# A change to a kernel

A Trainium2 kernel in Tile. Each change is traced through the code before it is run; then its result is given, and at the end why.

## The inputs

From the reference program:

~~~python
D_MODEL = 1024
BATCH = 1
SEQ = 512
DEPTH = 2
CHUNK = 64
LEFT_CHUNKS = 8
BAND = (LEFT_CHUNKS + 1) * CHUNK
HEAD_DIM = 64
N_HEADS_A = 8
N_HEADS_C = 8
WIDTH_A = N_HEADS_A * HEAD_DIM
WIDTH_C = N_HEADS_C * HEAD_DIM
POOL_WINDOWS = (2, 4, 8, 16)
N_POOL_GROUPS = 4
POOL_GROUP_DIM = 128
WIDTH_B = N_POOL_GROUPS * POOL_GROUP_DIM
REL_CLIP = 128
N_REL = 2 * REL_CLIP + 1
N_BRANCHES = 3
D_FF = 2816
Q_BLOCK = 128
N_MOD = 9
EPS = 1e-6
NEG_INF = -1e30
SPLIT_SIZES = (WIDTH_A, WIDTH_A, WIDTH_A, WIDTH_B, WIDTH_C, WIDTH_C, WIDTH_C, N_HEADS_C, N_BRANCHES * D_MODEL)
D_IN = sum(SPLIT_SIZES)
SPLIT_POINTS = tuple(int(p) for p in np.cumsum(SPLIT_SIZES)[:-1])
kernel_name = "hybrid_chunk_causal_encoder"
_drawn_inputs = setup_inputs
def setup_inputs(seed: int = 0) -> dict:
    key = jax.random.key(seed)
    ks = jax.random.split(key, 18)
    nrm = lambda k, shape, s: jax.random.normal(k, shape, jnp.float32) * s
    return {
        "x": nrm(ks[0], (BATCH, SEQ, D_MODEL), 1.0),
        "c": nrm(ks[1], (BATCH, D_MODEL), 1.0),
        "w_ada": nrm(ks[2], (DEPTH, D_MODEL, N_MOD * D_MODEL), 0.5 * D_MODEL ** -0.5),
        "b_ada": nrm(ks[3], (DEPTH, N_MOD * D_MODEL), 0.02),
        "norm_gain": 1.0 + nrm(ks[4], (DEPTH, 3, D_MODEL), 0.05),
        "ffn_w_gate": nrm(ks[5], (DEPTH, 2, D_MODEL, D_FF), D_MODEL ** -0.5),
        "ffn_w_up": nrm(ks[6], (DEPTH, 2, D_MODEL, D_FF), D_MODEL ** -0.5),
        "ffn_w_down": nrm(ks[7], (DEPTH, 2, D_FF, D_MODEL), D_FF ** -0.5),
        "w_in": nrm(ks[8], (DEPTH, D_MODEL, D_IN), D_MODEL ** -0.5),
        "qk_gain": 1.0 + nrm(ks[9], (DEPTH, 4, HEAD_DIM), 0.05),
        "rel_bias": nrm(ks[10], (DEPTH, N_HEADS_A, N_REL), 0.5),
        "forget_bias": 1.0 + 3.0 * jax.random.uniform(ks[11], (DEPTH, N_HEADS_C), jnp.float32),
        "w_pool": nrm(ks[12], (DEPTH, N_POOL_GROUPS, POOL_GROUP_DIM, POOL_GROUP_DIM), POOL_GROUP_DIM ** -0.5),
        "pool_scale": 1.0 + nrm(ks[13], (DEPTH, WIDTH_B), 0.05),
        "w_branch": nrm(ks[14], (DEPTH, N_BRANCHES, WIDTH_A, D_MODEL), WIDTH_A ** -0.5),
        "w_out": nrm(ks[15], (DEPTH, D_MODEL, D_MODEL), D_MODEL ** -0.5),
    }
def setup_inputs(seed=0):
    import zlib
    import numpy as np
    out = dict(_drawn_inputs(seed))
    spreads = {}
    factors = {'norm_gain': 2.765, 'qk_gain': 8.0, 'rel_bias': 4.331, 'pool_scale': 5.154}
    for name, (base, spread) in spreads.items():
        noise = np.random.default_rng([zlib.crc32(name.encode()), seed]).standard_normal(out[name].shape)
        drawn = base * np.exp(spread * noise) if base else spread * noise
        out[name] = __import__('jax').numpy.asarray(drawn.astype(out[name].dtype))
    for name, factor in factors.items():
        out[name] = (out[name] * factor).astype(out[name].dtype)
    return out
~~~

## The kernel

This version passes the check below. Parts that the changes do not touch are left out, as marked.

~~~python
import contextlib
import numpy as np
import concourse.bass as bass
import concourse.tile as tile
from concourse import mybir
from concourse.masks import make_identity
F32 = mybir.dt.float32
F32R = mybir.dt.float32r
I32 = mybir.dt.int32
AF = mybir.ActivationFunctionType
ALU = mybir.AluOpType
AX = mybir.AxisListType
P = 128
T = 512
D = 1024
KD = D // P
FF = 2816
KF = FF // P
L = 2
H = 8
HD = 64
NT = T // P
EPS = 1e-6
NEG = -1e30
BIG = 3.0e38
WINDOWS = (2, 4, 8, 16)
FVOFF = (0, 128, 384, 768)
FVLEN = 1280
def encoder_kernel(tc, xT, c, w_ada, b_ada, gains, w_gate, w_up, w_down, w_qkv, w_f, w_ubg,
# ... lines 30 to 32 left out
    def open_pool(**kw):
        p = tc.tile_pool(**kw)
        pools.append(p)
        return p.__enter__()
    cp = open_pool(name="consts", bufs=1)
    sb = open_pool(name="sb", bufs=1)
# ... lines 39 to 42 left out
    NB, NRAW = 17, 2
    def nm(s):
        uid[0] += 1
        return f"{s}_{uid[0]}"
    def st(shape, dt, tag, bufs):
        return sb.tile(shape, dt, tag=tag, bufs=bufs, name=nm(tag))
    WIDE, ENTRY, NARROW = 0, 8, 16
    def duo(shape, tag="w", place=WIDE):
        if tag == "ptb":
            st([P, 8], F32, "pad", 1)
            t, place = st([P, 4 * T], F32R, tag, 2), 0
            st([P, 16], F32, "pad2", 1)
        else:
            t = st([P, 4 * T + 64], F32R, tag, 3)
        n = int(np.prod(shape))
        parts = []
        for base in (0, 2 * T):
            v = t[:, base + place:base + place + n]
            if len(shape) == 2:
                v = v.rearrange("p (a b) -> p a b", a=shape[0])
            elif len(shape) == 3:
                v = v.rearrange("p (a b c) -> p a b c", a=shape[0], b=shape[1])
            parts.append(v)
        return parts
    def acc(shape=(P, T)):
        return ps.tile(list(shape), F32, tag="acc", bufs=4, name=nm("acc"))
    def mmt(shape=(P, T)):
        return ps.tile(list(shape), F32, tag="mm", bufs=4, name=nm("mm"))
    def blk(tag, dt=F32R):
        bufs = {"xv": 4, "v2": 4, "b": NB}[tag]
        return st([P, 2, T], dt, tag, bufs)
    def t1(cols=T):
        return st([P, cols], F32, "t1", 2)
    def t2(cols=T):
        return st([P, cols], F32, "t2", 3)
# ... lines 78 to 80 left out
    class Task:
        def __init__(self, due, fn, group=None):
            self.due, self.fn, self.group = due, fn, group
        def run(self):
            fn, self.fn = self.fn, None
            if fn is not None:
                fn()
    def later(delay, fn, group=None):
        t = Task(pe[0] + delay, fn, group)
        tasks.append(t)
        return t
    def poll(everything=False, group=None):
        if polling[0]:
            return
        polling[0] = True
        while True:
            ready = [t for t in tasks if t.fn is None or everything or t.due <= pe[0]
                     or (group is not None and t.group == group)]
            if not ready:
                break
            t = min(ready, key=lambda z: z.due)
            tasks.remove(t)
            t.run()
        polling[0] = False
    def triple(o, lh, ll, rh, rl, start, stop):
        poll()
        mm(o, lh, rh, start=start, stop=False)
        mm(o, lh, rl, start=False, stop=False)
        mm(o, ll, rh, start=False, stop=stop)
        pe[0] += 3.0 * max(o.shape[-1], 256) / T
    def add_product(o, lefts, rights, start):
        for k, ((lh, ll), (rh, rl)) in enumerate(zip(lefts, rights)):
            poll()
            mm(o, lh, rh, start=start and k == 0, stop=False, skip_group_check=True)
            mm(o, lh, rl, start=False, stop=False, skip_group_check=True)
            mm(o, ll, rh, start=False, stop=k == 3, skip_group_check=True)
            pe[0] += 3.0 * HALF / T
    ident = cp.tile([P, P], F32, name="ident")
    make_identity(nc, ident)
    ones = cp.tile([P, P], F32, name="ones")
    nc.vector.memset(ones, 1.0)
    silc = [st([P, D], F32, "b", NB)]
    sil_dram = dr.tile([1, D], F32, name="sil_dram")
# ... lines 124 to 142 left out
    badac = cp.tile([P, L, 9, KD], F32, name="badac")
    nc.sync.dma_start(badac, b_ada)
    gainc = cp.tile([P, L, 3, KD], F32, name="gainc")
    nc.sync.dma_start(gainc, gains)
    qkgc = cp.tile([P, L, 4], F32, name="qkgc")
    psc = cp.tile([P, L, 4], F32, name="psc")
    fbc = cp.tile([H, L], F32, name="fbc")
    icnt = cp.tile([P, 4, 16], F32, name="icnt")
    qg8 = cp.tile([P, L, 4], F32, name="qg8")
    def late_inputs():
        for tile_, src in ((qkgc, qk_gain), (psc, pool_scale), (fbc, fbias), (icnt, inv_cnt)):
            nc.sync.dma_start(tile_, src)
        nc.sync.dma_start(sil_dram, crow)
        nc.vector.tensor_scalar(qg8, qkgc, HD ** -0.5, None, op0=ALU.mult)
    hhi = cp.tile([P, KD, T], F32R, name="hhi")
    hlo = cp.tile([P, KD, T], F32R, name="hlo")
    x_dram = dr.tile([4, P, 2 * T], F32, name="x_dram")
    fv_dram = [dr.tile([H, FVLEN], F32, name=f"fv_dram{l}") for l in range(L)]
    last = {}
    @contextlib.contextmanager
    def after(what):
        if what in last:
            with tc.issue_after(last[what]):
                yield
        else:
            yield
    modc, apre = badac, gainc
    def mod_step(l, j, d, tag="raw"):
        raw = st([P, D], F32, tag, {"v2": 4, "raw": NRAW, "b": NB}[tag])
        with after("dma"):
            nc.sync.dma_start(raw, w_ada[l, j, d])
        dot = lambda: mod_dot(raw, l, j, d)
        return dot() if in_start[0] else dot
    def mod_dot(raw, l, j, d):
        m = modc[:, l, j, d:d + 1]
        with after("norm"):
# ... lines 179 to 194 left out
    mod_tag = ["v2"]
    loaded = []
    def mod_pop(behind=1):
        mod_flush(behind)
        if mod_ptr[0] < len(mod_queue):
            loaded.append(mod_step(*mod_queue[mod_ptr[0]], mod_tag[0]))
            mod_ptr[0] += 1
    def mod_due(l, j, count):
        return min(len(mod_queue), (l * 9 + j) * 8 + count - 16)
    def mod_flush(behind=0):
        while len(loaded) > behind:
            loaded.pop(0)()
    def mod_need(l, j, count=KD):
        due = mod_due(l, j, count)
        while mod_ptr[0] < due:
            mod_pop(2)
        while mod_ptr[0] - len(loaded) < due:
            loaded.pop(0)()
    MOD_RATE = [1.0]
    in_ffn = [True]
# ... lines 215 to 217 left out
    def behind(engine):
        if engine in gate:
            with tc.issue_after(gate[engine]):
                yield
        else:
            yield
    def side_work(side=True):
        mod_flush()
        if quiet[0] > 0:
            quiet[0] -= 1
            if quiet[0] == 0:
                gate.clear()
        elif side and in_ffn[0] and mod_tag[0] != "raw":
            mod_credit[0] += MOD_RATE[0]
            while mod_credit[0] >= 1.0:
                mod_credit[0] -= 1.0
                mod_pop()
    def wchunk(src, shape, side=True, spare=None, lo_eng=None, place=WIDE):
        lo_eng = lo_eng or nc.vector
        side_work(side)
        raw = st([P] + list(shape), F32, *(("b", NB) if spare else ("raw", NRAW)))
# ... lines 239 to 255 left out
        for _ in range(3):
# ... lines 257 to 265 left out
    def rsqrt(v, n):
        return list(rsqrt_steps(v, n))[-1]
    def xd(d):
        return x_blocks[d // 2][:, d % 2, :]
    HALF = T // 2
    class Norm:
        def __init__(self, l, s, xtag):
            self.l, self.s, self.xtag = l, s, xtag
            self.ssum = st([P, T], F32, "ssum", 1)
            self.xa = [None] * 4
            self.work = [None, None]
            self.state = [0, 0]
            self.pieces = [[], []]
        def sq(self, d, hs):
# ... lines 280 to 295 left out
            nc.scalar.activation(self.xa[d // 2][:, d % 2, cols], x, AF.Identity, scale=apre[:, self.l, self.s, d:d + 1])
        def front(self, hs, bank):
            if self.state[hs] > 0:
                return
            self.state[hs] = 1
            w = self.work[hs]
            pv = bank((P, 2))
            for t in range(2):
                mm(pv[:, t:t + 1], w[:, t * P:(t + 1) * P], ones[:, 0:1], start=True, stop=True)
            v = st([P, 2], F32, "nt_v", 2)
            nc.vector.tensor_scalar(v, pv, 1.0 / D, EPS, op0=ALU.mult, op1=ALU.add)
            r = rsqrt(v, 2)
            for t in range(2):
                nc.vector.tensor_scalar(w[:, HALF + t * P:HALF + (t + 1) * P], ident, r[:, t:t + 1], None, op0=ALU.mult)
        def back(self, hs, bank):
            self.back_start(hs, bank)
            while self.pieces[hs]:
                self.pieces[hs].pop(0)()
        def back_start(self, hs, bank):
# ... lines 315 to 322 left out
            def piece(d):
                b = modc[:, self.l, 3 * self.s, d:d + 1]
                t = self.xa[d // 2][:, d % 2, cols]
                nc.vector.tensor_tensor(t, rb, t, op=ALU.mult)
                hi = hhi[:, d, cols]
                a_ins = nc.scalar.activation(hi, t, AF.Identity, bias=b)
                v_ins = nc.vector.scalar_tensor_tensor(hlo[:, d, cols], t, b, hi.bitcast(F32),
                                                       op0=ALU.add, op1=ALU.subtract)
                gate["scalar"], gate["vector"] = a_ins.ins, v_ins.ins
                last["norm"] = v_ins.ins
            self.pieces[hs] = [lambda d=d: piece(d) for d in range(KD)]
            for d in range(KD):
                later(STEP * d, lambda d=d: self.pieces[hs].pop(0)() if len(self.pieces[hs]) == KD - d else None)
    def split_to(hi, lo, src):
        nc.scalar.copy(hi, src)
        nc.vector.tensor_tensor(lo, src, hi.bitcast(F32), op=ALU.subtract)
    def k_outer(chunk_src, nch, lhs_rhs, before_last=None):
        if before_last is None:
            parts, nheld = [(None, slice(0, T), [acc() for _ in range(4)])], 2
        else:
            parts = [(hs, slice(hs * HALF, (hs + 1) * HALF), [b((P, HALF)) for _ in range(4)])
                     for hs, b in enumerate((mmt, acc))]
            nheld = 3
        def go(part, j, chunks):
            _, cols, accs = part
            for c, hi, lo in chunks:
                for kk in range(2):
                    a, b, x, y = lhs_rhs(hi[:, kk, :], lo[:, kk, :], 2 * c + kk, j)
                    triple(accs[j], a, b, x[:, cols], y[:, cols], start=(c == 0 and kk == 0),
                           stop=(c == nch - 1 and kk == 1))
        held = []
# ... lines 354 to 368 left out
        for part in parts:
            for j in range(4):
                go(part, j, held[:-2])
            for j in range(4):
                go(part, j, held[-2:])
                yield j, part[0], part[2][j]
    def residual_tail(d, hs, acc_j, gate, nxt):
        cols = slice(0, T) if hs is None else slice(hs * HALF, (hs + 1) * HALF)
        x = xd(d)[:, cols]
        nc.vector.scalar_tensor_tensor(x, acc_j, gate, x, op0=ALU.mult, op1=ALU.add)
        if nxt is not None:
            nxt.norm.sq(d, hs)
            if d == KD - 1 and hs == 0:
                later(FRONT, lambda: nxt.norm.front(0, mmt))
                later(BACK, lambda: nxt.norm.back_start(0, mmt))
    FRONT, BACK, FRONT1, BACK1 = 8, 24, 16, 28
    FRONT2, BACK2 = 16, 28
    STEP = 3
    T_FIRST, T_STEP = 40, 16
    T_FIRST1, T_STEP1 = 8, 7
    FIRST, SECOND = slice(0, HALF), slice(HALF, T)
    def minus(o, a, b):
        nc.vector.tensor_tensor(o, a, b, op=ALU.subtract)
    class Blocks:
        def __init__(self, xa=None, bias=None):
            self.xa, self.bias = xa, bias
            self.full, self.parts = [None] * 4, [None] * 4
            steps = ((self.h, 0), (self.h, 2), (self.t1_t3, 0), (self.split, 0), (self.t2_t4, 0), (self.split, 2))
            self.todo = [lambda fn=fn, i=i + m: fn(i) for m in range(2) for fn, i in steps]
        def schedule(self, start, step):
            count = len(self.todo)
            for i in range(count):
                later(start + step * i, lambda i=i: self.todo.pop(0)() if len(self.todo) == count - i else None)
        def finish(self):
            while self.todo:
                self.todo.pop(0)()
        def h(self, q):
            if self.xa is None:
                self.full[q] = blk("v2", F32)
                k = slice(2 * q, 2 * q + 2)
                nc.vector.tensor_tensor(self.full[q], hhi[:, k, :].bitcast(F32), hlo[:, k, :].bitcast(F32), op=ALU.add)
            else:
                self.full[q] = self.xa[q]
                for a in range(2):
                    t = self.full[q][:, a, :]
                    nc.scalar.activation(t, t, AF.Identity, bias=self.bias[:, 2 * q + a:2 * q + a + 1])
        def t1_t3(self, m):
            b1, b2 = self.full[m], self.full[m + 2]
            minus(b1[:, :, FIRST], b1[:, :, SECOND], b1[:, :, FIRST])
            minus(b1[:, :, SECOND], b2[:, :, SECOND], b1[:, :, SECOND])
        def t2_t4(self, m):
            b1, b2 = self.full[m], self.full[m + 2]
            minus(b2[:, :, SECOND], b2[:, :, SECOND], b1[:, :, FIRST])
            minus(b2[:, :, FIRST], b2[:, :, FIRST], b2[:, :, SECOND])
        def split(self, q):
            self.parts[q] = blk("b"), blk("b")
            split_to(*self.parts[q], self.full[q])
        def operand(self, name):
            if name[0] == "B":
                k0 = 4 * (int(name[1]) - 1)
                cols = (FIRST, SECOND)[int(name[2]) - 1]
                return [(hhi[:, k0 + k, cols], hlo[:, k0 + k, cols]) for k in range(4)]
            q0, cols = {"T1": (0, FIRST), "T3": (0, SECOND), "T4": (2, FIRST), "T2": (2, SECOND)}[name]
            return [tuple(part[:, k % 2, cols] for part in self.parts[q0 + k // 2]) for k in range(4)]
    class Seven:
        def __init__(self, srcs, place):
            top, low = srcs
            self.place = place
            self.u = st([P, 2, 4, P], F32, "raw", NRAW)
            self.v = st([P, 2, 4, P], F32, "v2", 4)
            for tile_, parts in ((self.u, (low[:, :4], top[:, :4])), (self.v, (low[:, 4:], top[:, 4:]))):
                side_work()
                for i, part in enumerate(parts):
                    last["dma"] = nc.sync.dma_start(tile_[:, i], part).ins
        def put(self, name, pair, src):
            setattr(self, name, pair)
            act_(lambda: nc.scalar.copy(pair[0], src))
            vec_(lambda: nc.vector.tensor_tensor(pair[1], src, pair[0].bitcast(F32), op=ALU.subtract))
        def s1(self):
            vec_(lambda: nc.vector.tensor_tensor(self.u[:, 0], self.u[:, 0], self.v[:, 0], op=ALU.add))
        def a11(self):
            self.put("a", duo((4, P), "w", self.place), self.u[:, 1])
        def s234(self):
            vec_(lambda: nc.vector.tensor_tensor(self.u[:, 1], self.u[:, 0], self.u[:, 1], op=ALU.subtract))
            self.s34 = st([P, 2, 4, P], F32, "pta", 1)
            s2 = self.u[:, 1].unsqueeze(1).to_broadcast([P, 2, 4, P])
            vec_(lambda: nc.vector.tensor_tensor(self.s34, self.v, s2, op=ALU.subtract))
        def pair12(self):
            self.put("p12", duo((2, 4, P), "ptb"), self.u)
        def second(self):
            self.put("b", duo((2, 4, P), "w", self.place), self.v)
        def pair34(self):
            self.put("p34", duo((2, 4, P), "ptb"), self.s34)
        def prepare(self):
            for step in (self.s1, self.a11, self.s234, self.pair12, self.second, self.pair34):
                step()
        def left(self, name):
            if name == "A11":
                return [(self.a[0][:, k], self.a[1][:, k]) for k in range(4)]
            pair, i = {"A22": (self.b, 0), "A12": (self.b, 1), "S1": (self.p12, 0), "S2": (self.p12, 1),
                       "S3": (self.p34, 0), "S4": (self.p34, 1)}[name]
            return [(pair[0][:, i, k], pair[1][:, i, k]) for k in range(4)]
    order = {}
    def in_order(engine, fn):
        if engine in order:
            with tc.issue_after(order[engine]):
                order[engine] = fn().ins
        else:
            order[engine] = fn().ins
    act_ = lambda fn: in_order("act", fn)
    vec_ = lambda fn: in_order("vec", fn)
    def stretch(pairs, blocks, acts):
        srcs = [s for pair in pairs for s in pair]
        order.clear()
        todo = [Seven(srcs[n], ENTRY if n == 0 else NARROW) for n in range(2)]
        todo[0].prepare()
        tens = lambda o, a, b, op: vec_(lambda: nc.vector.tensor_tensor(o, a, b, op=op))
        snap = lambda o, src: act_(lambda: nc.scalar.copy(o, src))
        def use(up, half, part, silu, product):
            cols = slice(half * HALF, (half + 1) * HALF)
            if up:
                tens(product[:, cols], part, silu[:, cols], ALU.mult)
            else:
                act_(lambda: nc.scalar.activation(silu[:, cols], part, AF.Silu))
        def high(pr):
            a = blk("b")
            acts.append(a)
            snap(a[:, 0, :], pr)
            return a, pr
        def low(a, pr):
            tens(a[:, 1, :], pr, a[:, 0, :].bitcast(F32), ALU.subtract)
        before = None
        for n in range(len(srcs)):
            up = n % 2
            now = todo.pop(0)
            nxt = todo[0] if todo else None
            if n + 2 < len(srcs):
                todo.append(Seven(srcs[n + 2], NARROW))
            x, y, w = [(mmt if up else acc)((P, HALF)) for _ in range(3)]
            c = st([P, 3, HALF], F32, "v2", 4)
# ... lines 509 to 552 left out
    def apply(parts, func, **kw):
        o = t1(T)
        n = T // len(parts)
        for i, p in enumerate(parts):
            nc.scalar.activation(o[:, i * n:(i + 1) * n], p, func, **kw)
        return o
    class Ffn:
        def __init__(self, l, s):
            self.l, self.s, self.ms = l, s, 2 * s
            self.norm = self.early = None
        def gate_up(self, which, n, **kw):
            return wchunk((w_gate, w_up)[which][self.l, self.s, n], (KD, P), **kw)
        def prefetch(self, xtag):
            mod_need(self.l, 3 * self.ms + 1)
            self.norm = Norm(self.l, self.ms, xtag)
        def prefetch_weights(self):
            self.pre = [self.gate_up(0, 0, spare="ptb"), self.gate_up(1, 0, spare="ptb"), self.gate_up(0, 1, spare="b")]
        def unit(self, o, w, cols=slice(0, T), ks=range(KD)):
            for k in ks:
                triple(o[:, cols], w[0][:, k, :], w[1][:, k, :], hhi[:, k, cols], hlo[:, k, cols],
                       k == 0, k == KD - 1)
        def act(self, n, pg, pu, sg=None):
            if sg is None:
                sg = apply([pg], AF.Silu)
            pr = t2(T)
            parts = pu if isinstance(pu, list) else [pu]
            m = T // len(parts)
            for i, p in enumerate(parts):
                cols = slice(i * m, (i + 1) * m)
                nc.vector.tensor_tensor(pr[:, cols], p, sg[:, cols], op=ALU.mult)
            a = blk("b")
            split_to(a[:, 0, :], a[:, 1, :], pr)
            return a
        def run(self, nxt):
            l, s, ms = self.l, self.s, self.ms
            in_ffn[0] = True
            mod_tag[0] = "v2"
            parts = ((0, 6), (6, 8), (14, 8))
            for part, (f0, nf) in enumerate(parts):
# ... lines 592 to 638 left out
                for c0 in (0, T):
                    def src(c):
                        r0 = (f0 + 2 * c) * P
                        return w_down[l, s, r0:r0 + 2 * P, c0:c0 + T].rearrange("(k p) c -> p k c", p=P)
                    def ops(hi, lo, kt, j):
                        return (hi[:, j * P:(j + 1) * P], lo[:, j * P:(j + 1) * P],
                                acts[kt][:, 0, :], acts[kt][:, 1, :])
# ... lines 646 to 702 left out
            def product(d, w):
                for n in range(3):
                    for which in range(2):
                        i = 3 * which + n
                        triple(pgs[n][which], w[0][:, i, :], w[1][:, i, :], hhi[:, d, :], hlo[:, d, :],
                               d == 0, d == KD - 1)
# ... lines 709 to 719 left out
    def qkv_chunk(l, col, c, **kw):
        return wchunk(w_qkv[l, 2 * c * P:(2 * c + 2) * P, col * T:(col + 1) * T]
                      .rearrange("(k p) c -> p k c", p=P), (2, T), **kw)
    def proj(l, col, evac, pre=None, norm=None):
        accs = [acc() for _ in range(NT)]
        def three(t, k, hi, lo):
            tk = slice(t * P, (t + 1) * P)
            triple2(accs[t], hhi[:, k, tk], hlo[:, k, tk], hi, lo, k == 0, k == KD - 1)
# ... lines 728 to 753 left out
        held = [(c, *qkv_chunk(l, col, c)) for c in (2, 3)]
# ... lines 755 to 760 left out
    def triple2(o, lh, ll, rh, rl, start, stop):
        triple(o, lh, ll, rh, rl, start, stop)
    def proj_v(l, col, tag, res):
        vt = [None] * NT
        def evac(t, a):
            b = st([P, H, 2, HD], F32R, tag, 4)
            a3 = a.rearrange("p (h d) -> p h d", h=H)
            for odd in range(2):
                hi, lo = b[:, odd::2, odd, :], b[:, odd::2, 1 - odd, :]
                split_to(hi, lo, a3[:, odd::2, :])
            vt[t] = b
        yield from proj(l, col, evac)
        res.extend(vt)
    def proj_qk(l, col, gcol, is_q, res, pre=None, norm=None):
        lows = []
        qs = []
        def evac(t, a):
            if t == 0:
                qs.extend((st([P, NT, T], F32, "ptb", 2), st([P, NT, H], F32, "qss", 1)))
            qn, ss = qs
            nc.scalar.copy(qn[:, t, :], a)
            sq = t2(T)
            nc.scalar.activation(sq, a, AF.Square)
            nc.vector.tensor_reduce(ss[:, t, :], sq.rearrange("p (h d) -> p h d", h=H), axis=AX.X, op=ALU.add)
        yield from proj(l, col, evac, pre, norm)
        qn, ss = qs
        norm_of = {}
        def first():
            v = st([P, NT * H], F32, "nt_v32", 2)
            nc.vector.tensor_scalar(v, ss.rearrange("p t h -> p (t h)"), 1.0 / HD, EPS, op0=ALU.mult, op1=ALU.add)
            norm_of["steps"] = rsqrt_steps(v, NT * H)
            next(norm_of["steps"])
        def step():
            norm_of["r"] = next(norm_of["steps"])
        def scale(t):
            q3 = qn[:, t, :].rearrange("p (h d) -> p h d", h=H)
            r = norm_of["r"][:, t * H:(t + 1) * H].unsqueeze(2).to_broadcast([P, H, HD])
            nc.vector.tensor_tensor(q3, q3, r, op=ALU.mult)
# ... lines 799 to 819 left out
        todo = [first, step, step, step] + [lambda t=t: scale(t) for t in range(NT)]
# ... lines 821 to 824 left out
        def ready(p):
            if len(todo) >= 4 - p:
                if heads[0] < (Q_GATE if is_q else K_GATE)[p]:
                    later(8, lambda: ready(p))
                else:
                    while len(todo) >= 4 - p:
                        todo.pop(0)()
# ... lines 832 to 835 left out
    TURN = 52
    PACE = 5
    Q_GATE, K_GATE = (2, 3, 4, 5), (6, 7, 8, 9)
    def finish_turns(upto=3):
        for todo in turns:
            while len(todo) >= 4 - upto:
                todo.pop(0)()
    def forget(l):
        raw = st([P, KD, H], F32, "yl", 1)
# ... lines 845 to 874 left out
    def causal(dg):
        nc.gpsimd.affine_select(dg, dg, pattern=[[-1, P]], base=0, channel_multiplier=1,
                                compare_op=ALU.is_ge, fill=NEG)
    def strip_a(l, h):
        s = st([P, 768], F32, "strip", 2)
        nc.sync.dma_start(s[:, :T], rel[l, h])
        yield
        nc.gpsimd.memset(s[0:64, T - 64:T], NEG)
        r = [s[:, T - (i + 1) * P:T] for i in range(NT)]
        yield r
        yield r
        yield r
    def strip_c(l, h):
# ... lines 888 to 898 left out
        yield r + [z]
    def attention(qs, ks, vs, strip, ys, filler, budget, group):
        open_pt = {}
        def logits(h, i, strips):
# ... lines 903 to 922 left out
        def turn(h, i, pr):
# ... lines 924 to 937 left out
            if c == 1:
                later(LAG_V, lambda: weigh(h, half, pt), group)
        def weigh(h, half, pt):
            p, off = divmod(h, 2)
            rows = slice(off * HD, off * HD + HD)
# ... lines 943 to 957 left out
            nc.scalar.copy(y[rows, 0, cols], yl[rows, :])
            nc.gpsimd.tensor_tensor(y[rows, 1, cols], yl[rows, :], y[rows, 0, cols].bitcast(F32), op=ALU.subtract)
            pe[0] += 1.0 * nj
        ahead = strip(0)
        next(ahead)
        for h in range(H):
# ... lines 964 to 966 left out
            for i in range(NT):
# ... lines 968 to 973 left out
                if i == NT - 1:
                    heads[0] += 1
                poll()
                goal = pe[0] + budget
                while filler is not None and pe[0] < goal:
                    if next(filler, "end") == "end":
                        filler = None
                poll()
        if filler is not None:
            for _ in filler:
                pass
    LAG_T, LAG_V = 30, 14
    def pool_in(l, g):
        hi, lo = wchunk(w_ubg[l, g], (KD, P))
        pu = acc()
        for k in range(KD):
            triple(pu, hi[:, k, :], lo[:, k, :], hhi[:, k, :], hlo[:, k, :], k == 0, k == KD - 1)
        u = st([P, T + 16], F32, "b", NB)
        nc.gpsimd.memset(u[:, :16], 0.0)
        nc.scalar.copy(u[:, 16:], pu)
        return u
    def pool_front(l, g, u):
        w = WINDOWS[g]
        cur = u
        step = 1
        while step < w:
            nx = st([P, T + 16], F32, "strip", 2)
            nc.gpsimd.memset(nx[:, :16], 0.0)
            nc.vector.tensor_tensor(nx[:, 16:], cur[:, 16:], cur[:, 16 - step:T + 16 - step], op=ALU.add)
            cur = nx
            step *= 2
        hd = st([P, 16], F32, "hd", 1)
        nc.vector.tensor_tensor(hd, cur[:, 16:32], icnt[:, g, :], op=ALU.mult)
        df = st([P, T], F32, "ssum", 1)
        nc.vector.scalar_tensor_tensor(df[:, 16:], cur[:, 32:], 1.0 / w, u[:, 32:], op0=ALU.mult, op1=ALU.subtract)
        nc.vector.tensor_tensor(df[:, :16], hd, u[:, 16:32], op=ALU.subtract)
        b = st([P, 2, T], F32R, "ptb", 2)
        split_to(b[:, 0, :], b[:, 1, :], df)
        return b
    def pool_back(l, g, b, wp, ys):
        py = acc()
        triple(py, wp[0][:, g, :], wp[1][:, g, :], b[:, 0, :], b[:, 1, :], True, True)
        y = blk("b")
        sc = psc[:, l, g:g + 1]
        nc.scalar.activation(y[:, 0, :], py, AF.Identity, scale=sc)
        nc.vector.scalar_tensor_tensor(y[:, 1, :], py, sc, y[:, 0, :].bitcast(F32), op0=ALU.mult, op1=ALU.subtract)
        ys.append(y)
    def wpool_load(l):
        raw = st([P, 4, P], F32, "t1", 2)
        nc.sync.dma_start(raw, w_pool[l].rearrange("g c e -> c g e"))
        w = st([P, 2, 4, P], F32R, "pta", 1)
        split_to(w[:, 0], w[:, 1], raw)
        return w[:, 0], w[:, 1]
    def merge_units(l, n, ys, put):
        wb = [None]
        gates = {}
        def gate_of(d):
            if d % 2 == 0:
                wb[0] = wchunk(w_branch[l, n, d:d + 2].rearrange("a p k c -> p a k c"), (2, 4, P))
            gh, gl = wchunk(w_ubg[l, 4 + n * KD + d], (KD, P))
            pg = gates[d] = acc()
            for k in range(KD):
                triple(pg, gh[:, k, :], gl[:, k, :], hhi[:, k, :], hlo[:, k, :], k == 0, k == KD - 1)
                yield
        for d in range(KD):
            if d not in gates:
                yield from gate_of(d)
            if n == 0 and d == 0:
                yield from gate_of(1)
            pg = gates[d]
            bh, bl = wb[0]
            th = t1(T)
            nc.scalar.activation(th, pg, AF.Tanh, scale=0.5)
            pb = acc()
            if n == 0 and d == 0:
                poll(group="a")
            for k in range(4):
                triple(pb, bh[:, d % 2, k, :], bl[:, d % 2, k, :], ys[k][:, 0, :], ys[k][:, 1, :], k == 0, k == 3)
                yield
            put(d, pb, th)
    def drain(*gens):
        for it in gens:
            for _ in it:
                pass
    class Mixer:
        def __init__(self, l):
            self.l = l
        def prefetch(self, xtag):
            mod_need(self.l, 4)
            self.norm = Norm(self.l, 1, xtag)
        def prefetch_weights(self):
            self.pre = [qkv_chunk(self.l, 0, c, spare=t) for c, t in enumerate(("ptb", "ptb", "b"))]
        def run(self, nxt):
            l = self.l
            in_ffn[0] = False
            for b in range(4):
                nc.gpsimd.dma_start(x_dram[b], x_blocks[b].rearrange("p a t -> p (a t)"))
            g = qkgc[:, l, :]
            g8 = qg8[:, l, :]
            qa, ka, va, qc, kc, vc = [], [], [], [], [], []
            ya, yb, yc = [], [], []
            drain(proj_qk(l, 0, g8[:, 0:1], True, qa, self.pre, self.norm),
                  proj_qk(l, 1, g[:, 1:2], False, ka), forget(l),
                  proj_v(l, 2, "xv", va))
            finish_turns()
            turns.clear()
            heads[0] = 0
            def fill_a():
                yield from proj_qk(l, 3, g8[:, 2:3], True, qc)
                yield from proj_qk(l, 4, g[:, 3:4], False, kc)
                yield from proj_v(l, 5, "v2", vc)
            attention(qa, ka, va, lambda h: strip_a(l, h), ya, fill_a(), FILL_A, "a")
            m = []
            def put_a(d, pb, th):
                if d % 2 == 0:
                    m.append(blk("xv", F32))
                nc.vector.scalar_tensor_tensor(m[d // 2][:, d % 2, :], th, 1.0, pb, op0=ALU.add, op1=ALU.mult)
            def put_c(d, pb, th):
                md = m[d // 2][:, d % 2, :]
                tmp = t2(T)
                nc.vector.scalar_tensor_tensor(tmp, th, 1.0, pb, op0=ALU.add, op1=ALU.mult)
                nc.gpsimd.tensor_tensor(md, md, tmp, op=ALU.add)
            mh = []
            def put_b(d, pb, th):
                put_c(d, pb, th)
                b = blk("v2" if d < 4 else "b")
                split_to(b[:, 0, :], b[:, 1, :], m[d // 2][:, d % 2, :])
                mh.append(b)
            ubs = {}
            def fill_c():
                yield from merge_units(l, 0, ya, put_a)
            attention(qc, kc, vc, lambda h: strip_c(l, h), yc, fill_c(), FILL_C, "c")
            finish_turns()
            turns.clear()
            poll(True)
            silc[0] = st([P, D], F32, "b", NB)
            nc.sync.dma_start(silc[0], sil_dram.broadcast_to([P, D]))
            wp = wpool_load(l)
            mc = merge_units(l, 2, yc, put_c)
            us = []
            def pooled(gi):
                b = pool_front(l, gi, us[gi])
                later(30, lambda: pool_back(l, gi, b, wp, yb))
            for gi in range(4):
                us.append(pool_in(l, gi))
                later(28, lambda gi=gi: pooled(gi))
            in_ffn[0], mod_tag[0], MOD_RATE[0] = True, "b", 1.2
            drain(mc)
            poll(True)
            mb = merge_units(l, 1, yb, put_b)
            drain(mb)
            in_ffn[0], mod_tag[0] = False, "raw"
            for b in range(4):
                xb = blk("xv", F32)
                nc.sync.dma_start(xb, x_dram[b].rearrange("p (a t) -> p a t", a=2))
                x_blocks[b] = xb
            mod_need(l, 5)
            for c0 in (0, T):
                def src(c):
                    return w_out[l, 2 * c * P:(2 * c + 2) * P, c0:c0 + T].rearrange("(k p) c -> p k c", p=P)
                def ops(hi, lo, kt, j):
                    return (hi[:, j * P:(j + 1) * P], lo[:, j * P:(j + 1) * P], mh[kt][:, 0, :], mh[kt][:, 1, :])
                if c0 == 0:
                    nxt.prefetch("b")
                for j, hs, o in k_outer(src, 4, ops, nxt.prefetch_weights if c0 else None):
                    d = c0 // P + j
                    residual_tail(d, hs, o, modc[:, l, 5, d:d + 1], nxt)
    FILL_A, FILL_C = 9.0, 9.0
    phases = []
    for l in range(L):
        phases += [Ffn(l, 0), Mixer(l), Ffn(l, 1)]
    for i, ph in enumerate(phases):
        ph.run(phases[i + 1] if i + 1 < len(phases) else None)
    poll(True)
    for p in reversed(pools):
        p.__exit__(None, None, None)
_NAMES = ["xT", "c", "w_ada", "b_ada", "gains", "w_gate", "w_up", "w_down", "w_qkv", "w_f", "w_ubg",
          "qk_gain", "rel", "fbias", "w_pool", "pool_scale", "w_branch", "w_out", "inv_cnt", "w_first"]
def _layout(i):
    a = {k: np.asarray(v) for k, v in i.items()}
# ... lines 1154 to 1158 left out
    r["gains"] = a["norm_gain"].reshape(L, 3, KD, P).transpose(3, 0, 1, 2)
    tiles = lambda w: w.reshape(w.shape[:-2] + (KD, P, w.shape[-1] // P, P))
    r["w_gate"] = tiles(a["ffn_w_gate"]).transpose(0, 1, 4, 3, 2, 5)
    r["w_up"] = tiles(a["ffn_w_up"]).transpose(0, 1, 4, 3, 2, 5)
    r["w_down"] = a["ffn_w_down"]
    w = a["w_in"]
# ... lines 1165 to 1167 left out
    r["w_ubg"] = tiles(ubg).transpose(0, 3, 2, 1, 4)
# ... lines 1169 to 1178 left out
    first = [a[n][0, 0, :, :3 * P] for n in ("ffn_w_gate", "ffn_w_up")]
    r["w_first"] = np.concatenate(first, axis=1).reshape(KD, P, 6, P)
    return [np.ascontiguousarray(r[n]) for n in _NAMES]
def kernel(**inputs):
# ... lines 1183 to 1188 left out
    for name, a in zip(_NAMES, _layout(inputs)):
        arrays[f"in_{name}_dram"] = a
        args.append(nc.dram_tensor(f"in_{name}_dram", a.shape, _mybir.dt.from_np(a.dtype), kind="ExternalInput").ap())
    args.append(nc.dram_tensor("out_0_dram", (P, KD, T), _mybir.dt.from_np(np.dtype("float32")),
# ... lines 1193 to 1199 left out
~~~

## The check

Each version is built for the chip and then run in the instruction-level simulator with its race detector on. The run must end, and the outputs must be finite and agree with the reference within bounds. A version can fail by a data race, a semaphore race, a deadlock, NaN or inf, wrong values, a read of memory that it has not written, or a refusal by the build. The simulator fills memory that was never written with NaN and refuses most reads of bytes that still belong to an earlier tile. Tile gives a tile its slot at its first write; tiles of one tag take their slots in the order in which the code first writes them, while other ready work may be reordered; a deadlock over slots is found when the kernel is built.

## Change 1, to the kernel above

~~~diff
--- before.py
+++ after.py
@@ -431,11 +431,11 @@
             q0, cols = {"T1": (0, FIRST), "T3": (0, SECOND), "T4": (2, FIRST), "T2": (2, SECOND)}[name]
             return [tuple(part[:, k % 2, cols] for part in self.parts[q0 + k // 2]) for k in range(4)]
     class Seven:
-        def __init__(self, srcs, place):
+        def __init__(self, srcs, place, vtag="v2", stag="pta"):
             top, low = srcs
-            self.place = place
+            self.place, self.stag = place, stag
             self.u = st([P, 2, 4, P], F32, "raw", NRAW)
-            self.v = st([P, 2, 4, P], F32, "v2", 4)
+            self.v = st([P, 2, 4, P], F32, vtag, {"v2": 4, "b": NB}[vtag])
             for tile_, parts in ((self.u, (low[:, :4], top[:, :4])), (self.v, (low[:, 4:], top[:, 4:]))):
                 side_work()
                 for i, part in enumerate(parts):
@@ -450,7 +450,7 @@
             self.put("a", duo((4, P), "w", self.place), self.u[:, 1])
         def s234(self):
             vec_(lambda: nc.vector.tensor_tensor(self.u[:, 1], self.u[:, 0], self.u[:, 1], op=ALU.subtract))
-            self.s34 = st([P, 2, 4, P], F32, "pta", 1)
+            self.s34 = st([P, 2, 4, P], F32, self.stag, {"v2": 4, "pta": 1}[self.stag])
             s2 = self.u[:, 1].unsqueeze(1).to_broadcast([P, 2, 4, P])
             vec_(lambda: nc.vector.tensor_tensor(self.s34, self.v, s2, op=ALU.subtract))
         def pair12(self):
@@ -999,24 +999,28 @@
         while step < w:
             nx = st([P, T + 16], F32, "strip", 2)
             nc.gpsimd.memset(nx[:, :16], 0.0)
-            nc.vector.tensor_tensor(nx[:, 16:], cur[:, 16:], cur[:, 16 - step:T + 16 - step], op=ALU.add)
+            vec_(lambda nx=nx, cur=cur, step=step: nc.vector.tensor_tensor(
+                nx[:, 16:], cur[:, 16:], cur[:, 16 - step:T + 16 - step], op=ALU.add))
             cur = nx
             step *= 2
         hd = st([P, 16], F32, "hd", 1)
-        nc.vector.tensor_tensor(hd, cur[:, 16:32], icnt[:, g, :], op=ALU.mult)
+        vec_(lambda: nc.vector.tensor_tensor(hd, cur[:, 16:32], icnt[:, g, :], op=ALU.mult))
         df = st([P, T], F32, "ssum", 1)
-        nc.vector.scalar_tensor_tensor(df[:, 16:], cur[:, 32:], 1.0 / w, u[:, 32:], op0=ALU.mult, op1=ALU.subtract)
-        nc.vector.tensor_tensor(df[:, :16], hd, u[:, 16:32], op=ALU.subtract)
-        b = st([P, 2, T], F32R, "ptb", 2)
-        split_to(b[:, 0, :], b[:, 1, :], df)
+        vec_(lambda: nc.vector.scalar_tensor_tensor(df[:, 16:], cur[:, 32:], 1.0 / w, u[:, 32:], op0=ALU.mult,
+                                                    op1=ALU.subtract))
+        vec_(lambda: nc.vector.tensor_tensor(df[:, :16], hd, u[:, 16:32], op=ALU.subtract))
+        b = blk("b")
+        act_(lambda: nc.scalar.copy(b[:, 0, :], df))
+        vec_(lambda: nc.vector.tensor_tensor(b[:, 1, :], df, b[:, 0, :].bitcast(F32), op=ALU.subtract))
         return b
     def pool_back(l, g, b, wp, ys):
-        py = acc()
+        py = mmt()
         triple(py, wp[0][:, g, :], wp[1][:, g, :], b[:, 0, :], b[:, 1, :], True, True)
         y = blk("b")
         sc = psc[:, l, g:g + 1]
-        nc.scalar.activation(y[:, 0, :], py, AF.Identity, scale=sc)
-        nc.vector.scalar_tensor_tensor(y[:, 1, :], py, sc, y[:, 0, :].bitcast(F32), op0=ALU.mult, op1=ALU.subtract)
+        act_(lambda: nc.scalar.activation(y[:, 0, :], py, AF.Identity, scale=sc))
+        vec_(lambda: nc.vector.scalar_tensor_tensor(y[:, 1, :], py, sc, y[:, 0, :].bitcast(F32), op0=ALU.mult,
+                                                    op1=ALU.subtract))
         ys.append(y)
     def wpool_load(l):
         raw = st([P, 4, P], F32, "t1", 2)
@@ -1024,7 +1028,7 @@
         w = st([P, 2, 4, P], F32R, "pta", 1)
         split_to(w[:, 0], w[:, 1], raw)
         return w[:, 0], w[:, 1]
-    def merge_units(l, n, ys, put):
+    def merge_units(l, n, ys, put, tiles=KD):
         wb = [None]
         gates = {}
         def gate_of(d):
@@ -1035,7 +1039,7 @@
             for k in range(KD):
                 triple(pg, gh[:, k, :], gl[:, k, :], hhi[:, k, :], hlo[:, k, :], k == 0, k == KD - 1)
                 yield
-        for d in range(KD):
+        for d in range(tiles):
             if d not in gates:
                 yield from gate_of(d)
             if n == 0 and d == 0:
@@ -1051,6 +1055,63 @@
                 triple(pb, bh[:, d % 2, k, :], bl[:, d % 2, k, :], ys[k][:, 0, :], ys[k][:, 1, :], k == 0, k == 3)
                 yield
             put(d, pb, th)
+    def merge_pairs(l, jobs, first, blocks, extra):
+        gates = lambda n, d: [w_ubg[l, 4 + n * KD + d + i] for i in range(2)]
+        tens = lambda o, a, b, op: vec_(lambda: nc.vector.tensor_tensor(o, a, b, op=op))
+        snap = lambda o, src: act_(lambda: nc.scalar.copy(o, src))
+        todo = [first, Seven(gates(*jobs[1][:2]), ENTRY, stag="v2")]
+        for q, (n, d, ys, put) in enumerate(jobs):
+            now = todo.pop(0)
+            nxt = todo[0] if todo else None
+            x, y, w = [acc((P, HALF)) for _ in range(3)]
+            c = st([P, 3, HALF], F32, "v2", 4)
+            th = [t1(T), t1(T)]
+            go = lambda o, left, right, start: add_product(o, now.left(left), blocks.operand(right), start)
+            def tanh(i, half, part):
+                o = th[i][:, half * HALF:(half + 1) * HALF]
+                act_(lambda: nc.scalar.activation(o, part, AF.Tanh, scale=0.5))
+            go(x, "A11", "B11", True)
+            if nxt:
+                nxt.s1()
+            snap(y, x)
+            if nxt:
+                nxt.a11()
+                nxt.s234()
+            go(w, "S1", "T1", True)
+            snap(c[:, 2], w)
+            go(x, "S2", "T2", False)
+            snap(c[:, 0], x)
+            raw = st([P, 2, 4, P], F32, "raw", NRAW)
+            nc.sync.dma_start(raw, w_branch[l, n, d:d + 2].rearrange("a p k c -> p a k c"))
+            wb = duo((2, 4, P))
+            snap(wb[0], raw)
+            tens(wb[1], raw, wb[0].bitcast(F32), ALU.subtract)
+            if nxt:
+                nxt.pair12()
+            if q + 2 < len(jobs):
+                todo.append(Seven(gates(*jobs[q + 2][:2]), ENTRY, stag="v2"))
+            go(y, "A12", "B21", False)
+            go(x, "S3", "T3", False)
+            snap(c[:, 1], x)
+            go(w, "S4", "B22", False)
+            tens(c[:, 1], c[:, 1], c[:, 2], ALU.add)
+            tens(c[:, 0], w, c[:, 0], ALU.add)
+            tanh(0, 0, y)
+            tanh(0, 1, c[:, 0])
+            if nxt:
+                nxt.pair34()
+            go(x, "A22", "T4", False)
+            tanh(1, 0, x)
+            tanh(1, 1, c[:, 1])
+            if nxt:
+                nxt.second()
+            for i in range(2):
+                pb = mmt()
+                for k in range(4):
+                    triple(pb, wb[0][:, i, k, :], wb[1][:, i, k, :], ys[k][:, 0, :], ys[k][:, 1, :], k == 0, k == 3)
+                put(d + i, pb, th[i])
+                if extra:
+                    extra.pop(0)()
     def drain(*gens):
         for it in gens:
             for _ in it:
@@ -1091,14 +1152,19 @@
             def put_c(d, pb, th):
                 md = m[d // 2][:, d % 2, :]
                 tmp = t2(T)
-                nc.vector.scalar_tensor_tensor(tmp, th, 1.0, pb, op0=ALU.add, op1=ALU.mult)
+                vec_(lambda: nc.vector.scalar_tensor_tensor(tmp, th, 1.0, pb, op0=ALU.add, op1=ALU.mult))
                 nc.gpsimd.tensor_tensor(md, md, tmp, op=ALU.add)
-            mh = []
+            mh, waiting = [], []
+            def split_merged():
+                md, b = waiting.pop(0)
+                act_(lambda: nc.scalar.copy(b[:, 0, :], md))
+                vec_(lambda: nc.vector.tensor_tensor(b[:, 1, :], md, b[:, 0, :].bitcast(F32), op=ALU.subtract))
             def put_b(d, pb, th):
                 put_c(d, pb, th)
-                b = blk("v2" if d < 4 else "b")
-                split_to(b[:, 0, :], b[:, 1, :], m[d // 2][:, d % 2, :])
-                mh.append(b)
+                if waiting:
+                    split_merged()
+                mh.append(blk("v2" if d == 5 else "b"))
+                waiting.append((m[d // 2][:, d % 2, :], mh[-1]))
             ubs = {}
             def fill_c():
                 yield from merge_units(l, 0, ya, put_a)
@@ -1106,23 +1172,30 @@
             finish_turns()
             turns.clear()
             poll(True)
+            wp = wpool_load(l)
+            blocks = Blocks()
+            blocks.schedule(4, 7)
+            us = [pool_in(l, gi) for gi in range(4)]
+            order.clear()
+            first = Seven([w_ubg[l, 4 + 2 * KD + 2 + i] for i in range(2)], ENTRY, "b", "v2")
+            for n, _ in enumerate(merge_units(l, 2, yc, put_c, 2)):
+                if n == 11:
+                    blocks.finish()
+                    first.prepare()
+            bs = []
+            def front(gi):
+                return lambda: bs.append(pool_front(l, gi, us[gi]))
+            def back(gi):
+                return lambda: pool_back(l, gi, bs[gi], wp, yb)
+            def both(*steps):
+                return lambda: [step() for step in steps]
+            extra = [both(front(0), front(1)), both(back(0), back(1)), front(2), back(2), front(3), back(3)]
+            jobs = [(2, d, yc, put_c) for d in (2, 4, 6)] + [(1, d, yb, put_b) for d in (0, 2, 4, 6)]
+            merge_pairs(l, jobs, first, blocks, extra)
+            split_merged()
+            poll(True)
             silc[0] = st([P, D], F32, "b", NB)
             nc.sync.dma_start(silc[0], sil_dram.broadcast_to([P, D]))
-            wp = wpool_load(l)
-            mc = merge_units(l, 2, yc, put_c)
-            us = []
-            def pooled(gi):
-                b = pool_front(l, gi, us[gi])
-                later(30, lambda: pool_back(l, gi, b, wp, yb))
-            for gi in range(4):
-                us.append(pool_in(l, gi))
-                later(28, lambda gi=gi: pooled(gi))
-            in_ffn[0], mod_tag[0], MOD_RATE[0] = True, "b", 1.2
-            drain(mc)
-            poll(True)
-            mb = merge_units(l, 1, yb, put_b)
-            drain(mb)
-            in_ffn[0], mod_tag[0] = False, "raw"
             for b in range(4):
                 xb = blk("xv", F32)
                 nc.sync.dma_start(xb, x_dram[b].rearrange("p (a t) -> p a t", a=2))
~~~

### Trace

1. The diff in order:
 - `Seven.__init__`: `v` may use tag "b" (17) instead of "v2" (4). `s34` may use "v2" instead of "pta" (1).
 - `pool_front`: ops go through `vec_`/`act_`, and the result moves from "ptb" to "b".
 - `pool_back`: `py` moves from "acc" to "mm".
 - `merge_units`: gains a `tiles` count.
 - New `merge_pairs`: two gates at once by seven products. Tags "raw" 2, "w" 3, "ptb" 2, "v2" 4, "acc" 4, "mm" 4, "t1" 2.
 - `put_c`, `put_b`: ordered ops; `mh` is in "b" except d=5 in "v2"; the split is delayed by one.
 - `Mixer.run`: `Blocks` built during `pool_in`; `first` prepared at n == 11 of a two-tile `merge_units`; pooling interleaved; `silc` reload moved later; mod prefetch switches removed.

2. Algebra of `merge_pairs`. `u[0]`=A21, `u[1]`=A11, `v[0]`=A22, `v[1]`=A12. S1=A21+A22, S2=S1-A11, S3=A22-S2, S4=A12-S2. `t1_t3` leaves T1=B12-B11 and T3=B22-B12. `t2_t4` leaves T2=B22-T1 and T4=B21-T2. Then y=A11·B11+A12·B21=C11. x after S2·T2 is U2, and after S3·T3 is U3. `c[:,0]`=w+U2 with w=S1T1+S4B22, which is C12. `c[:,1]`=U3+S1T1=C22. x+A22·T4=C21. All four are right, and the four `tanh` calls place them by tile and half.

3. Seeding `y`: `snap(y, x)` is a ScalarE write to PSUM, followed by `go(y, "A12", "B21", False)`. The Trainium skill (PSUM page) says such writes do not change the has_written bits, and that a matmul without `first_mm` adds only where the bit is set. Are the bits set in y's bank? The printed "acc" tiles used just before are `pool_in`, gate and branch product tiles of 512 columns, and later ones are 256 columns from column 0. Any of them leaves columns 0..255 set on all partitions. The seed is added to.

4. Tag "b" (17) at `first`. Live: yc 4 (their allocation is in the omitted part of `attention`; "b" is assumed), `us` 4, `parts` 8, `first.v` 1. The sum is 17 and fits. In `merge_pairs`, `first.v` is dead. `front(0)` takes the 17th; u0 is dead by then, and `front(1)` takes that slot. `back` likewise takes one and frees one. At q=5: yb 4 + parts 8 + mh0..4 = 17, with mh5 in "v2". At q=6, mh6 and mh7 come after the last product has read `parts`. It fits.

5. Tag "v2" (4). `Blocks.h` takes four, after `vc` is finished. They fall due at pe+4 to pe+81, inside the 96 units of four `pool_in` calls. `first.s34` then reuses a dead one. In a middle trip of `merge_pairs`: `nxt.v`, `c`, `nxt.s34`, next `v` = 4. `c` and `s34` die before the next `c`. It fits. "raw" (2): `nxt.u` plus the branch `raw`, then the q+2 `u` after `pair12`. It fits. "pta": only `wp`, since `s34` left it.

6. Tag "w" (3) in `merge_pairs`. `now.a` is read only by `go(x, "A11", "B11", True)`, so it is dead before `nxt.a11()` must be filled. Then `now.b`, `nxt.a`, `wb` = 3. `nxt.second()` comes after `go(x, "A22", "T4", False)`, the last reader of `now.b`. It fits, with no slot to spare.

7. Tag "w" in the two-tile `merge_units`, counted by yields. d=0: `gate_of(0)` takes `wb[0] = wchunk(...)` (one duo) and the gate chunk (one duo), and yields n=0..7. The branch product yields n=8..11. At n == 11 the caller runs `first.prepare()`.
 - `a11`: `duo((4, P), "w", ...)` takes one.
 - `pair12` and `pair34` use "ptb", two slots, both free now that `pool_front` has left the tag.
 - `second`: `duo((2, 4, P), "w", ...)` takes one.
 Gate chunk 0 is dead by then. Live: `wb[0]`, `first.a`, `first.b` = 3 of 3.

8. Is `wb[0]` really still live? d=1 is odd, so `if d % 2 == 0` does not reload it, and `bh[:, d % 2, k, :]` with d=1 reads it. It is live until the branch product of d=1.

9. The generator resumes with d=1. `put_c(0)` runs, then `gate_of(1)` calls `wchunk(w_ubg[l, 4 + n * KD + d], (KD, P))` with no spare. Part of `wchunk` is left out, but its default `place=WIDE` is an offset that only `duo` uses, and `duo`'s default tag is "w". That is a fourth "w" tile. Which of the three can be released first?
 - `wb[0]`: released by the four triples into `pb` of d=1.
 - `first.a`, `first.b`: released by `go(x, "A11", ...)` and by the "A12" and "A22" products in `merge_pairs` at q=0.

10. Could the scheduler lift one of those readers ahead of gate 1? `pb = acc()` of d=1 has tag "acc", and so does `pg = gates[1] = acc()`, which is written earlier in the code. Tiles of one tag are first written in code order, so `pb` waits for `pg`'s first write. That write is the first gate-1 matmul, which needs the fourth "w" tile filled. The `merge_pairs` accumulators `x, y, w` are "acc" tiles later still. Reordering does not help: gate chunk 1 waits for a "w" slot, every "w" slot waits for a matmul into a later "acc" tile, and those wait for gate 1's own tile. The cycle closes.

11. Was the count within bounds before? Formerly `merge_units` held `wb` and one or two gate chunks, with no prepared `Seven` beside them. The stretch code prepares `first`'s counterpart with a and b only in "w". So the new n == 11 point is what exceeds three.

12. The rest. `silc[0]` reload now precedes `mod_need(l, 5)`, which makes the next dots. In between, `in_ffn[0]` is False, so `side_work` pops nothing. `mod_tag` may stay at its earlier value (lines of `Ffn.run` are left out). With "v2", three raws plus mh5 is four, which fits. `split_merged()` after `merge_pairs` writes the eighth `mh` before `w_out`. `extra` has six entries, used at q=0..2, so `yb` is complete before q=3. PSUM: "acc" 3 of 4, "mm" for `pb` and `py`; GpSimd touches only SBUF.

13. Weighing. Algebra, seeding, and the counts of "b", "v2" and "raw" close. The one fault is the fourth "w" tile in step 9. It does not depend on timing and would be met while the schedule is built, before any value is computed. The only unseen support is that `wchunk` without a spare takes its pair from "w". The forecast is a slot deadlock at build.

Verdict before the run: it deadlocks (chance of passing: 7 in 100).

### Result

The version deadlocked.

~~~text
DeadlockException: Deadlock detected!
Tile xv_1627_8613 (needed by I-8614, InstDMACopy from kernel.py::1201) is waiting for a slot of tag 'xv' of pool 'sb' (bufs=4); all of that tag's slots are held by xv_1115_6058, xv_1169_6266, xv_1255_6589, xv_1341_6912.
Tile strip_1466_7549 (needed by I-7550, InstMemset from kernel.py::1001) is waiting for a slot of tag 'strip' of pool 'sb' (bufs=2); all of that tag's slots are held by strip_1461_7535, strip_1465_7546.
Tile raw_1448_7440 (needed by I-7441, InstDMACopy from kernel.py::1085) is waiting for a slot of tag 'raw' of pool 'sb' (bufs=2); all of that tag's slots are held by raw_1432_7334, raw_1438_7382.
Tile w_1433_7336 (needed by I-7337, InstTensorCopy from kernel.py::248) is waiting for a slot of tag 'w' of pool 'sb' (bufs=3); all of that tag's slots are held by w_1416_7263, w_1422_7312, w_1427_7323.
If the tiles on a line above must be live at the same time, raise bufs= for their tag or give some of them another tag.
  line 1267, in kernel: with _tile.TileContext(nc) as tc:
~~~

## Trying a fix

Steps 7 to 10 found it: `w_1433` is gate chunk 1's pair, split from `raw_1432`, and `w_1416`, `w_1422`, `w_1427` are `wb[0]`, `first.a`, `first.b`. The other three lines wait behind it. `first` has to be prepared after gate 1's last product.

~~~diff
--- before.py
+++ after.py
@@ -1180,5 +1180,5 @@
             first = Seven([w_ubg[l, 4 + 2 * KD + 2 + i] for i in range(2)], ENTRY, "b", "v2")
             for n, _ in enumerate(merge_units(l, 2, yc, put_c, 2)):
-                if n == 11:
+                if n == 19:
                     blocks.finish()
                     first.prepare()
~~~

Yields 12 to 19 are gate 1's products. At n == 19 both gate chunks have had their last reader, so `first.a` and `first.b` take their slots beside `wb[0]`: three of three. `first.u` now keeps one "raw" slot through gate 1, which leaves one for the chunks in turn, and `first.v` stays the 17th "b" tile without another "b" write between. The main risk is a second fault in left-out lines, such as the "b" tiles during `w_out`. Chance of passing: 80 in 100.

The patched version passed the check.

The run confirms that preparing `first` after gate 1's products breaks the cycle; the patched version was not run on a chip. The patch cures the fault. "`first` has to be prepared after gate 1's last product" is too strong: by the count it is enough that one of the two "w" requests waits. The other steps could stay at n == 11 with `second` alone called at n == 19. Taking `first.v` as 17th in "b" guesses `yc`'s tag.

## Why change 1 failed

The rule, from the check's description: tiles of one tag are first written in code order, so a slot cannot be freed by a reader that itself waits, here through another tag's order, for the tile asking for it. Before the change no `Seven` was prepared inside `merge_units`: a branch pair and at most two gate pairs filled the three "w" slots, and each gate's reader came before the next request.

On a chip. The build stops while the instructions are being ordered, so no program exists and nothing reaches a chip.

The trace in hindsight. The forecast was right. Steps 7 to 10 decided it, with the correct three holders and the correct fourth request. Step 9 rested on left-out `wchunk` lines for the tag "w"; the message's line for that pair confirms it. Step 4 assumed that `yc` lies in "b", and step 7 assumed both "ptb" slots free; neither is printed. Step 12 left the value of `mod_tag` open. The patched version keeps those allocations, prepares `first` later, and passes, so no slot deadlock remains in "b", "v2", "raw" or "ptb", and the ScalarE seeding of `y` gives values within bounds in the simulator.

To carry over. When a change prepares operands part-way through a generator, list every tile of the tag still live at that yield, including one a later trip reuses (`wb[0]` at odd `d`), and add the next tile the generator will request. If these are more than the tag's slots, check whether every holder's last reader waits for that request, by data, by a forced order or by a tag's write order.
